# A change to a kernel

A Trainium2 kernel in Tile. Each change is traced through the code before it is run; then its result is given, and at the end why.

## The inputs

From the reference program:

~~~python
D_MODEL = 2048
BATCH = 1
SEQ = 1024
DEPTH = 1
D_MIX = D_MODEL
RWKV_W = D_MIX // 2
HGRN_W = D_MIX - RWKV_W
RWKV_HEAD = 64
RWKV_HEADS = RWKV_W // RWKV_HEAD
HGRN_EXPAND = 128
HGRN_HEADS = HGRN_W // HGRN_EXPAND
HGRN_DV = HGRN_W // HGRN_HEADS
DECAY_LORA = 96
A_LORA = 96
CHUNK = 64
NORM_EPS = 1e-6
LNX_EPS = 64e-5
N_RWKV_COLS = 4 * RWKV_W + DECAY_LORA + A_LORA
N_HGRN_COLS = 4 * HGRN_W
N_IN = N_RWKV_COLS + N_HGRN_COLS
kernel_name = "hymba_rwkv7_hgrn2_layer"
_first_inputs = setup_inputs
_narrow_inputs = setup_inputs
_drawn_inputs = setup_inputs
def setup_inputs(seed: int = 0) -> dict:
    key = jax.random.key(seed)
    ks = jax.random.split(key, 20)
    f32 = jnp.float32
    nrm = lambda k, s, sc: (jax.random.normal(k, s, f32) * sc)
    return {
        "x": nrm(ks[0], (BATCH, SEQ, D_MODEL), 1.0),
        "norm_g": 1.0 + nrm(ks[1], (DEPTH, D_MODEL), 0.02),
        "w_in": nrm(ks[2], (DEPTH, D_MODEL, N_IN), D_MODEL ** -0.5),
        "mu": jax.random.uniform(ks[3], (DEPTH, N_RWKV_COLS), f32, 0.0, 1.0),
        "w0": jax.random.uniform(ks[4], (DEPTH, RWKV_W), f32, -4.0, 0.0),
        "w2": nrm(ks[5], (DEPTH, DECAY_LORA, RWKV_W), 0.1),
        "a0": nrm(ks[6], (DEPTH, RWKV_W), 0.1),
        "a2": nrm(ks[7], (DEPTH, A_LORA, RWKV_W), 0.1),
        "k_k": 0.85 + nrm(ks[8], (DEPTH, RWKV_W), 0.02),
        "k_a": 1.0 + nrm(ks[9], (DEPTH, RWKV_W), 0.02),
        "r_k": nrm(ks[10], (DEPTH, RWKV_HEADS, RWKV_HEAD), 0.1),
        "lnx_w": 1.0 + nrm(ks[11], (DEPTH, RWKV_W), 0.02),
        "lnx_b": nrm(ks[12], (DEPTH, RWKV_W), 0.01),
        "hgrn_norm_g": 1.0 + nrm(ks[13], (DEPTH, HGRN_W), 0.02),
        "lb_param": nrm(ks[14], (DEPTH + 1, HGRN_W), 0.1),
        "w_out": nrm(ks[15], (DEPTH, D_MIX, D_MODEL), D_MIX ** -0.5),
        "final_g": 1.0 + nrm(ks[16], (D_MODEL,), 0.02),
    }
def setup_inputs(seed=0):
    import zlib
    import numpy as np
    out = dict(_first_inputs(seed))
    spreads = {}
    factors = {'a0': 4.554,
     'k_k': 8.0,
     'k_a': 8.0,
     'lnx_w': 8.0,
     'lnx_b': 8.0,
     'hgrn_norm_g': 7.459,
     'final_g': 2.899}
    for name, (base, spread) in spreads.items():
        noise = np.random.default_rng([zlib.crc32(name.encode()), seed]).standard_normal(out[name].shape)
        drawn = base * np.exp(spread * noise) if base else spread * noise
        out[name] = __import__('jax').numpy.asarray(drawn.astype(out[name].dtype))
    for name, factor in factors.items():
        out[name] = (out[name] * factor).astype(out[name].dtype)
    return out
def setup_inputs(seed=0):
    out = dict(_narrow_inputs(seed))
    wider = {'k_k': 11.39,
     'k_a': 3.76,
     'lnx_w': 5.09,
     'lnx_b': 10.34,
     'hgrn_norm_g': 4.25,
     'final_g': 3.26}
    for name, times in wider.items():
        mean = out[name].mean()
        out[name] = (mean + times * (out[name] - mean)).astype(out[name].dtype)
    return out
def setup_inputs(seed=0):
    import zlib
    import numpy as np
    out = dict(_drawn_inputs(seed))
    spreads = {}
    factors = {}
    for name, (base, spread) in spreads.items():
        noise = np.random.default_rng([zlib.crc32(name.encode()), seed]).standard_normal(out[name].shape)
        drawn = base * np.exp(spread * noise) if base else spread * noise
        out[name] = __import__('jax').numpy.asarray(drawn.astype(out[name].dtype))
    for name, factor in factors.items():
        out[name] = (out[name] * factor).astype(out[name].dtype)
    return out
~~~

## The kernel

This version passes the check below. Parts that the changes do not touch are left out, as marked.

~~~python
# ... lines 1 to 4 stand in the diff
import concourse.tile as tile
from concourse import mybir
F32 = mybir.dt.float32
F32R = mybir.dt.float32r
U8 = mybir.dt.uint8
AF = mybir.ActivationFunctionType
ALU = mybir.AluOpType
AX = mybir.AxisListType
P = 128
T = 1024
D = 2048
W = 1024
HT = 512
NK = D // P
NP = 8
LORA = 96
KS = 8
# ... lines 22 to 30 left out
CID, CBU, CPB, CPK, CBO, CO2, CRS, CIQ, NCST = 0, 128, 256, 512, 768, 896, 898, 1410, 1666
LEVELS = (1, 2, 4, 8, 16, 32)
def shape_constants():
# ... lines 34 to 36 left out
    hs, ss = (p // 32) % 2, 32 * (p // 64) + p % 32
    c[:, CBU : CBU + P] = hs[:, None] == (p // 64)[None, :]
    t = np.arange(64)
    for base, s in ((CPB, ss), (CPK, p % 64)):
        le = s[:, None] <= t[None, :]
        lt = s[:, None] < t[None, :]
        c[:, base : base + 256] = np.concatenate([le, lt, lt, le], axis=1)
    c[:, CBO : CBO + P] = (p // 64)[:, None] == (p // 64)[None, :]
    c[:, CO2 : CO2 + 2] = (p // 64)[:, None] == np.arange(2)[None, :]
    c[:, CRS : CRS + HT] = (np.arange(HT) % 64 != 0)[None, :]
# ... lines 47 to 53 stand in the diff
        lo = 2 * b * (u // b)
        m[:, P + 64 * l : P + 64 * (l + 1)] = (p[:, None] >= lo) & (p[:, None] < lo + b)
    return c, m
# ... lines 57 to 62 stand in the diff
    def constants(self, cst, msk, vecs):
        nc, cp = self.nc, self.cp
        self.cst = cp.tile([P, CIQ], F32, name="cst")
        self.csrc = cst
        self.msk = cp.tile([P, P + 64 * len(LEVELS)], U8, name="msk")
# ... lines 68 to 74 stand in the diff
        v = self.vec
        self.omu = cp.tile([P, 34], F32, name="omu")
        nc.vector.tensor_scalar(self.omu[:, 0:32], v[:, VMU : VMU + 32], -1.0, 1.0, op0=ALU.mult, op1=ALU.add)
        nc.vector.tensor_scalar(self.omu[:, 32:34], v[:, VMWD : VMWD + 2], -1.0, 1.0, op0=ALU.mult, op1=ALU.add)
        self.hw0 = cp.tile([P, NP], F32, name="hw0")
        self.ha0 = cp.tile([P, NP], F32, name="ha0")
        self.hka = cp.tile([P, NP], F32, name="hka")
        self.oka = cp.tile([P, NP], F32, name="oka")
        self.hhn = cp.tile([P, NP], F32, name="hhn")
        for dst, off in ((self.hw0, VW0), (self.ha0, VA0), (self.hka, VKA), (self.hhn, VHN)):
# ... lines 85 to 95 left out
        lb = cp.tile([P, NP], F32, name="lb")
        nc.vector.tensor_tensor(lb, e[:, 0, :], mx, op=ALU.mult)
        self.fm = cp.tile([P, NP], F32, name="fm")
        self.fc = cp.tile([P, NP], F32, name="fc")
        nc.vector.tensor_scalar(self.fm, lb, -0.5, 0.5, op0=ALU.mult, op1=ALU.add)
        nc.vector.tensor_tensor(self.fc, lb, self.fm, op=ALU.add)
    def scan_state(self, ctx):
# ... lines 103 to 110 stand in the diff
        self.Bb = sp.tile([P, 8, P], F32, name="Bb")
        self.Kb = sp.tile([P, 8, P], F32, name="Kb")
        self.Vt = sp.tile([P, 8, P], F32, name="Vt")
# ... lines 114 to 120 stand in the diff
        return self.ps.tile([P, 512], F32, name=tag, tag=tag, bufs=bufs)
    def pg(self):
        return self.psum("g", 2)
    def pm(self):
        return self.psum("m", 3)
    def pc(self):
# ... lines 127 to 135 stand in the diff
            nc.gpsimd.tensor_copy(self.carry[:rows, col : col + 1], s[:rows, HT : HT + 1])
        else:
            nc.gpsimd.tensor_copy(s[:rows, 0:1], self.carry[:rows, col : col + 1])
        nc.vector.scalar_tensor_tensor(
            dst, ps[:rows, :], self.omu[:rows, col : col + 1], s[:rows, 0:HT], op0=ALU.mult, op1=ALU.add
        )
# ... lines 142 to 148 stand in the diff
            nc.scalar.activation(th, t, AF.Tanh, scale=0.5)
            nc.vector.scalar_tensor_tensor(t, th, 1.0, t, op0=ALU.add, op1=ALU.mult)
        return t
    def hgrn_evac(self, which, i, ps):
        nc = self.nc
        if which == 0:
            th = self.tmp("th", 2)
            nc.scalar.activation(th, ps, AF.Tanh, scale=0.5)
            f = self.tmp("hf")
            nc.vector.tensor_scalar(
                f, th, self.fm[:, i : i + 1], self.fc[:, i : i + 1], op0=ALU.mult, op1=ALU.add
            )
            k = self.tmp("hk")
            nc.vector.tensor_scalar(k, f, -1.0, 1.0, op0=ALU.mult, op1=ALU.add)
            return f, k
        if which == 1:
            q = self.sp.tile([P, 4, 192], F32, name="hq", tag="hq")
            nc.scalar.copy(q[:, :, 0:P], ps.rearrange("p (c t) -> p c t", c=4))
            return q
        if which == 2:
            v = self.tmp("hv")
            nc.scalar.copy(v, ps)
            return v
        th = self.tmp("th", 2)
        nc.scalar.activation(th, ps, AF.Tanh, scale=0.5)
        g = self.tmp("hg")
        nc.vector.scalar_tensor_tensor(g, th, 1.0, ps, op0=ALU.add, op1=ALU.mult)
        return g
    def hgrn_scan(self, i, half, f, k, q, v, g, y):
        nc, ident = self.nc, self.ident
        nch = 4
        cs = [slice(c * P, (c + 1) * P) for c in range(nch)]
        pt = self.pm()
        for c in range(nch):
            nc.tensor.transpose(pt[:, cs[c]], v[:, cs[c]], ident)
        vt = self.tmp("hvt")
        nc.scalar.copy(vt, pt)
        qp = self.tmp("hqp")
        nc.vector.tensor_tensor(
# ... lines 188 to 195 stand in the diff
            plv = pl[:, 0:384].rearrange("p (c n) -> p c n", c=2)
            for c in (0, 1):
                nc.tensor.matmul(plv[:, c, :], lhsT=k[:, cs[c0 + c]], rhs=q[:, c0 + c, :], start=True, stop=True)
            nc.vector.copy_predicated(
                AT[:, c0 : c0 + 2, :], self.msk[:, 0:P].unsqueeze(1).broadcast_to([P, 2, P]), plv[:, :, 0:P]
            )
            nc.vector.copy_predicated(
                AT[:, c0 : c0 + 2, :].rearrange("p c (u e) -> p c u e", e=2)[:, :, :, 1],
# ... lines 204 to 208 left out
        for l in range(1, 8):
# ... lines 210 to 215 left out
            nc.vector.tensor_tensor(
                kv[:, :, 0, :], kv[:, :, 0, :], tv[:, :, 1:2].broadcast_to([P, n, h]), op=ALU.mult
            )
            nc.vector.tensor_tensor(
                qv[:, :, 1, :], qv[:, :, 1, :], tv[:, :, 0:1].broadcast_to([P, n, h]), op=ALU.mult
            )
# ... lines 222 to 229 stand in the diff
            rows = P if b < 64 else 64
            for c in range(nch):
                nc.tensor.matmul(
                    pl[:rows, c * 64 : (c + 1) * 64],
                    lhsT=k[:, c * P : c * P + rows],
# ... lines 235 to 248 left out
        pk = self.pm()
        for c in range(nch):
            nc.tensor.transpose(pk[:, cs[c]], k[:, cs[c]], ident)
        kt = self.tmp("hkt", tag="hq")
        nc.scalar.copy(kt, pk)
        yield
        yield
# ... lines 256 to 265 stand in the diff
            )
        yield
        yield
        po = self.pm()
# ... lines 270 to 276 stand in the diff
            nc.scalar.activation(sq[:, cs[c]], po[:, cs[c]], AF.Square, accum_out=ss[:, c : c + 1])
        nc.gpsimd.tensor_scalar(ss[:, 0:nch], ss[:, 0:nch], 1.0 / P, NORM_EPS, op0=ALU.mult, op1=ALU.add)
        nc.gpsimd.tensor_tensor(ss[:, 4 : 4 + nch], ss[:, 0:nch], self.mhalf[:, 0:nch], op=ALU.pow)
        yield
# ... lines 281 to 283 left out
        on = self.tmp("on", tag="hv")
        for c in range(nch):
            nc.scalar.activation(on[:, cs[c]], po[:, cs[c]], AF.Copy, scale=ss[:, 4 + c : 5 + c])
        yield
        yield
        pt = self.pm()
        for c in range(nch):
# ... lines 291 to 297 stand in the diff
        col = slice(i * P, (i + 1) * P)
# ... lines 299 to 306 stand in the diff
        nc.scalar.activation(ksq, kk, AF.Square)
        yield
        yield
        yield
        pz = self.pm()
        nc.tensor.matmul(pz, lhsT=wa[:, 0, :], rhs=thwd, start=True, stop=True)
        thw = self.tmp("th", 2)
        nc.scalar.activation(thw, pz, AF.Tanh, scale=0.5, bias=one(self.hw0))
# ... lines 315 to 319 left out
        nc.scalar.activation(Em, G, AF.Exp, scale=0.5 * C0)
# ... lines 321 to 324 left out
        nc.scalar.activation(tha, pz, AF.Tanh, scale=0.5, bias=one(self.ha0))
# ... lines 326 to 352 left out
        nc.vector.scalar_tensor_tensor(ab, tha, 1.0, kk, op0=ALU.add, op1=ALU.mult)
        yield
        for h in (0, 1):
            hp = slice(64 * h, 64 * h + 64)
            nc.vector.tensor_tensor(
                Bb.rearrange("p c (b h t) -> p c b h t", b=2, h=2)[hp, :, :, h, :],
                ab.rearrange("p (c b t) -> p c b t", b=2, t=32)[hp],
                Em.rearrange("p (c b t) -> p c b t", b=2, t=32)[hp],
                op=ALU.mult,
            )
            yield
        nc.vector.tensor_tensor(AR[:, :, 0:4:3, :], par(r), Ev[:, :, :, 1:65], op=ALU.mult)
# ... lines 365 to 370 stand in the diff
            for c in range(4 * q, 4 * q + 4):
                nc.tensor.matmul(
                    pp[:, (c % 4) * P : (c % 4 + 1) * P], lhsT=Bb[:, c, :],
                    rhs=AR[:, c // 2, 2 * (c % 2) : 2 * (c % 2) + 2, :], start=True, stop=True,
                )
            for c in range(4 * q, 4 * q + 4):
                nc.vector.scalar_tensor_tensor(
                    PB[:, c, :], pp[:, (c % 4) * P : (c % 4 + 1) * P], D2[:, c : c + 1],
# ... lines 379 to 397 stand in the diff
            yield
        for q in (0, 1):
            pt = self.pm()
            for c in range(4 * q, 4 * q + 4):
                nc.tensor.transpose(pt[0:64, (c % 4) * P : (c % 4 + 1) * P], v[:, 64 * c : 64 * c + 64], ident)
            for h in (0, 1):
                nc.scalar.copy(
                    Vt[64 * h : 64 * h + 64, 4 * q : 4 * q + 4, 64 * h : 64 * h + 64],
# ... lines 406 to 440 left out
        for q in (0, 1):
            pt = self.pm()
# ... lines 443 to 447 left out
        for t in range(1, 32):
            w = sp.tile([P, 8, 32], F32, name="Xw")
            nc.vector.tensor_tensor(
                w[:, :, 0 : t + 1], X[:, :, 0 : t + 1],
                L[:, 0 : t + 1, t].unsqueeze(1).broadcast_to([P, 8, t + 1]), op=ALU.mult,
            )
# ... lines 454 to 467 stand in the diff
        for b in (0, 1):
# ... lines 469 to 477 stand in the diff
            pt = self.pm()
            for c in range(4 * q, 4 * q + 4):
                nc.tensor.transpose(pt[:, (c % 4) * P : (c % 4 + 1) * P], Bb[:, c, :], ident)
            for c in range(4 * q, 4 * q + 4):
                nc.scalar.activation(
                    Bt[:, c, :], pt[:, (c % 4) * P : (c % 4 + 1) * P], AF.Copy, scale=D2[:, c : c + 1]
# ... lines 484 to 486 left out
        for _ in range(XWAIT):
# ... lines 488 to 502 left out
        for c in range(8):
            nc.tensor.matmul(
                p2[0:32, 64 * c : 64 * c + 64], lhsT=Y1[:, c, :], rhs=self.Xh[:, c, :], start=True, stop=True
            )
        for e in (0, 1):
            nc.scalar.copy(
                TT[64 * (1 - e) : 64 * (1 - e) + 32, e::2, 64:P],
                p2[0:32, :].rearrange("p (j e t) -> p j e t", e=2, t=64)[:, :, e, :],
# ... lines 511 to 517 stand in the diff
            wc = Ep[:, c, 64:65]
            ps = self.pc()
            nc.tensor.matmul(ps[:, 0:P], lhsT=PK[:, c, :], rhs=Vt[:, c, :], start=True, stop=False)
            nc.tensor.matmul(ps[:, 0:P], lhsT=AR[:, c // 2, 2 * e : 2 * e + 2, :], rhs=S, start=False, stop=True)
            R = sp.tile([P, P], F32, name="R", bufs=2)
            nc.vector.tensor_copy(R, ps[:, 0:P])
            SW = sp.tile([P, P], F32, name="SW", bufs=2)
            nc.scalar.activation(SW, S, AF.Copy, scale=wc)
            yield
            pu = self.pc()
            nc.tensor.matmul(pu[:, 0:P], lhsT=TT[:, c, :], rhs=R, start=True, stop=True)
            U = sp.tile([P, P], F32, name="U", bufs=2)
            nc.vector.tensor_tensor(U, pu[:, 0:P], cst[:, CBU : CBU + P], op=ALU.mult)
            pq = self.pc()
            nc.tensor.matmul(pq[:, 0:P], lhsT=Kt[:, c, :], rhs=Vt[:, c, :], start=True, stop=False)
            yield
            nc.tensor.matmul(pq[:, 0:P], lhsT=Bt[:, c, :], rhs=U, start=False, stop=True)
            nc.vector.scalar_tensor_tensor(S, pq[:, 0:P], wc, SW, op0=ALU.mult, op1=ALU.add)
# ... lines 536 to 541 stand in the diff
        nc.gpsimd.tensor_scalar_mul(st[:, 0, :], st[:, 0, :], 1.0 / 64)
        yield
        yield
        nc.vector.tensor_tensor(Yg, Yg, st[:, 0, :].unsqueeze(2).broadcast_to([P, 8, 64]), op=ALU.subtract)
        sq = self.tmp("th", 2)
        nc.scalar.activation(sq, Y.rearrange("p j n -> p (j n)"), AF.Square)
# ... lines 548 to 555 left out
        nc.vector.tensor_tensor(Yg, Yg, st[:, 2, :].unsqueeze(2).broadcast_to([P, 8, 64]), op=ALU.mult)
        yield
        yield
        pt = self.pm()
        for j in range(4):
            nc.tensor.transpose(pt[:, j * P : (j + 1) * P], Y[:, j, :], ident)
# ... lines 562 to 568 stand in the diff
        nc.vector.tensor_tensor(lo, src, hi.bitcast(F32), op=ALU.subtract)
    def weights(self, blocks):
        self.blocks, self.block, self.edge = blocks, 0, 0
        self.raws, self.parts = [], []
    def feed(self, part):
        nc, wp = self.nc, self.wp
        per, end = NK // KH, len(self.blocks) * (NK // KH)
        ahead = min(part + DAHEAD, max(part, self.edge) + SAHEAD - 1, end)
        while len(self.raws) * (KS // KH) < ahead:
            w, col, n = self.blocks[len(self.raws) // (NK // KS)]
            kb = len(self.raws) % (NK // KS)
            raw = wp.tile([P, KS, P], F32, name="raw", bufs=RAWB)
            nc.sync.dma_start(
                out=raw[:, :, 0:n],
                in_=w[kb * KS * P : (kb + 1) * KS * P, col : col + n].rearrange("(k p) c -> p k c", p=P),
            )
            self.raws.append(raw)
        while len(self.parts) < min(part + SAHEAD, end):
            m = len(self.parts)
            n = self.blocks[m // per][2]
            raw = self.raws[m // (KS // KH)]
            k0 = (m % (KS // KH)) * KH
            hi = wp.tile([P, KH, P], F32R, name="whi", bufs=WB)
# ... lines 592 to 598 stand in the diff
        for m in range(NK // KH):
            part = self.block * (NK // KH) + m
            self.feed(part)
            hi, lo = self.parts[part]
            for k in range(KH):
                kk = m * KH + k
                x = xs[kk]
                nc.tensor.matmul(ps[0:n, :], lhsT=hi[:, k, 0:n], rhs=x[:, 0, :], start=kk == 0, stop=False)
                nc.tensor.matmul(ps[0:n, :], lhsT=hi[:, k, 0:n], rhs=x[:, 1, :], start=False, stop=False)
                nc.tensor.matmul(ps[0:n, :], lhsT=lo[:, k, 0:n], rhs=x[:, 0, :], start=False, stop=kk == NK - 1)
# ... lines 609 to 615 stand in the diff
        self.evac = lambda: evac(ps)
    def step(self):
        for lane in list(self.scans):
            todo = self.scans[lane]
            if next(todo[0], self) is self:
                todo.pop(0)
# ... lines 622 to 628 stand in the diff
        nc.gpsimd.tensor_tensor(ss, ss, self.mhalf[:, 0:n], op=ALU.pow)
# ... lines 630 to 725 stand in the diff
        ctx.enter_context(tc.manual_schedule())
# ... lines 727 to 747 stand in the diff
                    L.shifted(lora["w"], ps, 32, L.vec[:, VMWD : VMWD + 1], half, LORA)
                    nc.scalar.activation(lora["w"], lora["w"], AF.Tanh)
# ... lines 750 to 803 stand in the diff
        b = np.asarray(b).reshape(-1)
        if b.size == LORA:
            b = np.concatenate([b, np.zeros(P - LORA, b.dtype)])
        cols.append(b.reshape(-1, P).T)
    return np.ascontiguousarray(np.concatenate(cols, axis=1))
def kernel(x, norm_g, w_in, mu, w0, w2, a0, a2, k_k, k_a, r_k, lnx_w, lnx_b, hgrn_norm_g, lb_param, w_out, final_g):
    import concourse.bacc as bacc
# ... lines 811 to 815 left out
    cst, msk = shape_constants()
# ... lines 817 to 830 left out
    aps = [nc.dram_tensor(f"in_{n}", a.shape, mybir.dt.from_np(a.dtype), kind="ExternalInput").ap() for n, a in ins.items()]
    aps.append(nc.dram_tensor("out", (T, D), F32, kind="ExternalOutput").ap())
# ... lines 833 to 836 left out
~~~

## The check

Each version is built for the chip and then run in the instruction-level simulator with its race detector on. The run must end, and the outputs must be finite and agree with the reference within bounds. A version can fail by a data race, a semaphore race, a deadlock, NaN or inf, wrong values, a read of memory that it has not written, or a refusal by the build. The simulator fills memory that was never written with NaN and refuses most reads of bytes that still belong to an earlier tile. Tile gives a tile its slot at its first write; tiles of one tag take their slots in the order in which the code first writes them, while other ready work may be reordered; a deadlock over slots is found when the kernel is built.

## Change 1, to the kernel above

~~~diff
--- before.py
+++ after.py
@@ -1,4 +1,5 @@
 import math
+from functools import partial
 from contextlib import ExitStack
 import numpy as np
 import concourse.bass as bass
@@ -47,7 +48,7 @@
     q = p // 32
     iq = np.arange(8)[None, :, None] + 8 * q[:, None, None] == np.arange(32)[None, None, :]
     c[:, CIQ : CIQ + 256] = iq.reshape(P, 256)
-    m = np.zeros((P, P + 64 * len(LEVELS)), np.uint8)
+    m = np.zeros((P, P + 64 * len(LEVELS)), np.float32)
     m[:, :P] = np.eye(P)
     u = np.arange(64)
     for l, b in enumerate(LEVELS):
@@ -57,6 +58,7 @@
 class Layer:
     def __init__(self, ctx, tc):
         self.tc, self.nc = tc, tc.nc
+        self.sq = getattr(self.nc, "gpsimd")
         self.cp = ctx.enter_context(tc.tile_pool(name="const", bufs=1))
         self.ps = ctx.enter_context(tc.tile_pool(name="ps", bufs=1, space=bass.MemoryType.PSUM))
         self.dr = ctx.enter_context(tc.tile_pool(name="dr", bufs=1, space=bass.MemoryType.DRAM))
@@ -68,7 +70,7 @@
         self.vec = cp.tile([P, NVEC], F32, name="vec")
         nc.sync.dma_start(out=self.vec, in_=vecs)
         nc.sync.dma_start(out=self.cst, in_=cst[:, 0:CIQ])
-        nc.sync.dma_start(out=self.msk, in_=msk)
+        self.msrc = msk
         self.ident = self.cst[:, CID : CID + P]
         self.mhalf = cp.tile([P, 8], F32, name="mhalf")
         nc.vector.memset(self.mhalf, -0.5)
@@ -103,8 +105,11 @@
         nc = self.nc
         self.sp = ctx.enter_context(self.tc.tile_pool(name="scan", bufs=1))
         sp = self.sp
-        self.S = sp.tile([P, NP, P], F32, name="S")
-        self.HS = sp.tile([P, NP, P], F32, name="HS")
+        mf = sp.tile([P, P + 64 * len(LEVELS)], F32, name="mf", tag="PB")
+        nc.sync.dma_start(out=mf, in_=self.msrc)
+        nc.gpsimd.tensor_copy(self.msk, mf)
+        self.rstate = [self.dr.tile([P, P], F32, name=f"rstate{i}") for i in range(NP)]
+        self.hstate = [self.dr.tile([P, P], F32, name=f"hstate{i}") for i in range(NP)]
         self.carry = sp.tile([P, 34], F32, name="carry")
         self.AT = sp.tile([P, 4, P], F32, name="AT")
         self.Ep = sp.tile([P, 8, 65], F32, name="Ep")
@@ -114,7 +119,7 @@
         self.TT = sp.tile([P, 8, P], F32, name="TT")
         self.Pb = sp.tile([64, 8, 64], F32, name="Pb")
         self.Xh = sp.tile([64, 8, 64], F32, name="Xh")
-        for t in (self.S, self.HS, self.AT, self.Bb, self.Kb, self.Vt, self.TT, self.Pb, self.Xh):
+        for t in (self.AT, self.Bb, self.Kb, self.Vt, self.TT, self.Pb, self.Xh):
             nc.gpsimd.memset(t, 0.0)
         nc.gpsimd.memset(self.Ep[:, :, 0:1], 1.0)
     def psum(self, tag, bufs):
@@ -127,9 +132,11 @@
         return self.psum("c", 3)
     def tmp(self, name, bufs=1, n=HT, parts=P, tag=None):
         return self.sp.tile([parts, n], F32, name=name, tag=tag or name, bufs=bufs)
+    def col_tile(self, name):
+        return self.ap.tile([P, HT + 1], F32, name=name, tag="a", bufs=AB)
     def shifted(self, dst, ps, col, mu, half, rows=P):
         nc = self.nc
-        s = self.tmp("shift", 2, HT + 1)
+        s = self.col_tile("shift")
         nc.scalar.activation(s[:rows, 1:], ps[:rows, :], AF.Copy, scale=mu[:rows])
         if half == 0:
             nc.gpsimd.memset(s[:rows, 0:1], 0.0)
@@ -142,7 +149,7 @@
     def rwkv_evac(self, which, i, half, ps):
         nc = self.nc
         mu = self.vec[:, VMU + 8 * which + i : VMU + 8 * which + i + 1]
-        t = self.tmp(("r_", "k_", "v_", "g_")[which], (1, 1, 1, 2)[which])
+        t = self.col_tile(("r_", "k_", "v_", "g_")[which])[:, 0:HT]
         self.shifted(t, ps, 8 * which + i, mu, half)
         if which == 3:
             th = self.tmp("th", 2)
@@ -188,8 +195,8 @@
             qp.rearrange("p (c t) -> p c t", c=nch), q[:, :, 0:P], f.rearrange("p (c t) -> p c t", c=nch), op=ALU.mult
         )
         nc.scalar.copy(q[:, :, P:192], qp.rearrange("p (c u e) -> p c u e", c=nch, e=2)[:, :, :, 1])
-        yield
-        yield
+        for _ in range(HW0):
+            yield
         AT = self.AT
         for c0 in (0, 2):
             pl = self.pm()
@@ -222,8 +229,8 @@
             nt = self.sp.tile([P, n], F32, name=f"tot{b}")
             nc.vector.tensor_tensor(nt, tv[:, :, 0], tv[:, :, 1], op=ALU.mult)
             tot = nt
-            yield
-            yield
+            for _ in range(HW1):
+                yield
             if b == P:
                 break
             pl = self.pm()
@@ -256,10 +263,12 @@
         psu = self.pm()
         for c in range(nch):
             nc.tensor.matmul(psu[:, cs[c]], lhsT=kt[:, cs[c]], rhs=vt[:, cs[c]], start=True, stop=True)
-        st = self.sp.tile([P, 3, P], F32, name="hst")
-        S0 = self.HS[:, i, :]
-        s3 = self.sp.tile([P, P], F32, name="hs3")
-        states = [S0, st[:, 0, :], st[:, 1, :], st[:, 2, :], s3]
+        st = self.sp.tile([P, 5, P], F32, name="hst")
+        states = [st[:, c, :] for c in range(5)]
+        if half == 0:
+            nc.gpsimd.memset(states[0], 0.0)
+        else:
+            self.sq.dma_start(out=states[0], in_=self.hstate[i])
         for c in range(nch):
             nc.vector.scalar_tensor_tensor(
                 states[c + 1], states[c], tot[:, c : c + 1], psu[:, cs[c]], op0=ALU.mult, op1=ALU.add
@@ -270,7 +279,8 @@
         for c in range(nch):
             nc.tensor.matmul(po[:, cs[c]], lhsT=AT[:, c, :], rhs=vt[:, cs[c]], start=True, stop=False)
             nc.tensor.matmul(po[:, cs[c]], lhsT=qp[:, cs[c]], rhs=states[c], start=False, stop=True)
-        nc.gpsimd.tensor_copy(S0, s3)
+        if half == 0:
+            self.sq.dma_start(out=self.hstate[i], in_=states[4])
         ss = self.tmp("hss", 1, 8)
         sq = self.tmp("th", 2)
         for c in range(nch):
@@ -291,7 +301,7 @@
             nc.tensor.transpose(pt[:, cs[c]], on[:, cs[c]], ident)
         yt = self.tmp("yt", tag="hf")
         nc.vector.scalar_tensor_tensor(yt, pt, self.hhn[:, i : i + 1], g, op0=ALU.mult, op1=ALU.mult)
-        nc.sync.dma_start(out=y, in_=yt)
+        self.sq.dma_start(out=y, in_=yt)
     def rwkv_scan(self, i, half, r, k, v, g, thwd, adm, w2, a2, lsc, xsc, y):
         nc, sp, ident, cst = self.nc, self.sp, self.ident, self.cst
         Ep, Bb, Kb, Vt, TT = self.Ep, self.Bb, self.Kb, self.Vt, self.TT
@@ -299,8 +309,13 @@
         one = lambda tile_, off=0: tile_[:, off + i : off + i + 1]
         ch = lambda x: x.rearrange("p (c t) -> p c t", t=64)
         wa = sp.tile([LORA, 2, P], F32, name="wa")
-        nc.sync.dma_start(out=wa[:, 0, :], in_=w2[:, col])
-        nc.sync.dma_start(out=wa[:, 1, :], in_=a2[:, col])
+        self.sq.dma_start(out=wa[:, 0, :], in_=w2[:, col])
+        self.sq.dma_start(out=wa[:, 1, :], in_=a2[:, col])
+        S = sp.tile([P, P], F32, name="S", bufs=2)
+        if half == 0:
+            nc.gpsimd.memset(S, 0.0)
+        else:
+            self.sq.dma_start(out=S, in_=self.rstate[i])
         kk = self.tmp("kk")
         nc.scalar.activation(kk, k, AF.Copy, scale=one(self.vec, VKK))
         ksq = self.tmp("ksq")
@@ -365,6 +380,8 @@
         yield
         PB = sp.tile([P, 8, P], F32, name="PB")
         PBv = PB.rearrange("p (j e) t -> p j (e t)", e=2)
+        for _ in range(PW):
+            yield
         for q in (0, 1):
             yield
             pp = self.pm()
@@ -379,19 +396,22 @@
                     cst[:, CPB + (c % 2) * P : CPB + (c % 2 + 1) * P], op0=ALU.mult, op1=ALU.mult,
                 )
         yield
+        q_ = self.sq
         for b in (0, 1):
             for h in (0, 1):
                 rows = slice(64 * b + 32 * h, 64 * b + 32 * h + 32)
                 for e in (0, 1):
-                    nc.sync.dma_start(
+                    q_.dma_start(
                         out=lsc[b, e::2, h, :, :].rearrange("j s t -> s j t"),
                         in_=PBv[rows, :, 64 + 64 * e + 32 * b : 96 + 64 * e + 32 * b],
                     )
         L = sp.tile([P, 32, 32], F32, name="L")
-        for q in range(4):
-            nc.sync.dma_start(out=L[32 * q : 32 * q + 32], in_=lsc.rearrange("b c h s t -> (b c h) s t"))
+        q_.dma_start(
+            out=L.rearrange("p s t -> p (s t)"),
+            in_=lsc.rearrange("b c h s t -> (b c h) (s t)").unsqueeze(0).broadcast_to([4, 32, 1024]),
+        )
         X = sp.tile([P, 8, 32], F32, name="X")
-        nc.sync.dma_start(out=X.rearrange("p j t -> p (j t)"), in_=self.csrc[:, CIQ : CIQ + 256])
+        self.sq.dma_start(out=X.rearrange("p j t -> p (j t)"), in_=self.csrc[:, CIQ : CIQ + 256])
         for h in (0, 1):
             hp = slice(64 * h, 64 * h + 64)
             nc.vector.tensor_tensor(Kb[hp, :, 64 * h : 64 * h + 64], ch(km)[hp], ch(Em)[hp], op=ALU.mult)
@@ -454,14 +474,13 @@
             nc.vector.tensor_reduce(X[:, :, t : t + 1], w[:, :, 0 : t + 1], axis=AX.X, op=ALU.add)
             if t % SUB == SUB - 1:
                 yield
-        for q in range(4):
-            nc.sync.dma_start(
-                out=xsc.rearrange("b c h s t -> (b c h) s t")[:, 8 * q : 8 * q + 8, :], in_=X[32 * q : 32 * q + 32]
-            )
+        q_.dma_start(
+            out=xsc.rearrange("b c h (q s) t -> q (b c h) (s t)", q=4), in_=X.rearrange("p s t -> p (s t)")
+        )
         Xl = sp.tile([64, 8, 32], F32, name="Xl", tag="X")
+        q_.dma_start(out=Xl, in_=xsc[0].rearrange("c h s t -> (h s) c t"))
         for h in (0, 1):
-            nc.sync.dma_start(out=Xl[32 * h : 32 * h + 32], in_=xsc[0, :, h].rearrange("c s t -> s c t"))
-            nc.sync.dma_start(
+            q_.dma_start(
                 out=self.Xh[32 * h : 32 * h + 32, :, 32 * h : 32 * h + 32],
                 in_=xsc[1, :, h].rearrange("c s t -> s c t"),
             )
@@ -469,9 +488,9 @@
             for e in (0, 1):
                 ab0 = 64 * (1 - e) + 32 * b
                 for h in (0, 1):
-                    nc.sync.dma_start(
+                    q_.dma_start(
                         out=TT[ab0 : ab0 + 32, e::2, 64 * b + 32 * h : 64 * b + 32 * h + 32],
-                        in_=xsc[b, e::2, h].rearrange("c s t -> s c t"),
+                        in_=xsc[b, e::2, h].rearrange("j s t -> s j t"),
                     )
         Bt = sp.tile([P, 8, P], F32, name="Bt", tag="L")
         for q in (0, 1):
@@ -511,7 +530,6 @@
             )
         yield
         Y = sp.tile([P, 4, P], F32, name="Y", tag="kk")
-        S = self.S[:, i, :]
         for c in range(8):
             e = c % 2
             yr = slice(64 * e, 64 * e + 64)
@@ -536,6 +554,8 @@
             nc.tensor.matmul(ps[:, P : 2 * P], lhsT=PB[:, c, :], rhs=U, start=True, stop=True)
             nc.vector.tensor_tensor(Y[yr, c // 2, :], ps[yr, P : 2 * P], R[yr, :], op=ALU.add)
             yield
+        if half == 0:
+            self.sq.dma_start(out=self.rstate[i], in_=S)
         Yg = Y.rearrange("p j (h n) -> p (j h) n", h=2)
         st = self.sp.tile([P, 3, 8], F32, name="gn")
         nc.vector.tensor_reduce(st[:, 0, :].unsqueeze(2), Yg, axis=AX.X, op=ALU.add)
@@ -562,7 +582,7 @@
         yt = self.tmp("yt", tag="ksq")
         nc.vector.scalar_tensor_tensor(yt, pt, one(self.vec, VLW), bv, op0=ALU.mult, op1=ALU.add)
         nc.vector.scalar_tensor_tensor(yt, yt, 0.5, g, op0=ALU.mult, op1=ALU.mult)
-        nc.sync.dma_start(out=y, in_=yt)
+        self.sq.dma_start(out=y, in_=yt)
     def split(self, hi, lo, src):
         nc = self.nc
         nc.scalar.copy(hi, src)
@@ -592,7 +612,7 @@
             lo = wp.tile([P, KH, P], F32R, name="wlo", bufs=WB)
             self.split(hi[:, :, 0:n], lo[:, :, 0:n], raw[:, k0 : k0 + KH, 0:n])
             self.parts.append((hi, lo))
-    def gemm(self, xs, evac):
+    def gemm(self, xs, evac, refill=None):
         nc = self.nc
         n = self.blocks[self.block][2]
         ps = self.pg()
@@ -609,7 +629,11 @@
                 if kk == EVAC and self.evac:
                     self.evac()
                     self.evac = None
+                if refill and kk:
+                    next(refill)
                 self.step()
+        if refill:
+            next(refill)
         self.block += 1
         if self.evac:
             self.evac()
@@ -622,7 +646,16 @@
                 if not todo:
                     del self.scans[lane]
     def queue(self, lane, scan):
-        self.scans.setdefault(lane, []).append(scan)
+        where = self.held if self.hold and lane == "out" else self.scans
+        where.setdefault(lane, []).append(scan)
+    def release(self):
+        for lane, todo in self.held.items():
+            self.scans.setdefault(lane, []).extend(todo)
+        self.held = {}
+    def flush(self):
+        if self.evac:
+            self.evac()
+        self.evac = None
     def rstd(self, ss, n, count):
         nc = self.nc
         nc.gpsimd.tensor_scalar(ss, ss, 1.0 / count, NORM_EPS, op0=ALU.mult, op1=ALU.add)
@@ -630,96 +663,150 @@
     def x_slots(self):
         return [self.xp.tile([P, 2, HT], F32R, name="xs", tag="xs", bufs=NK) for _ in range(NK)]
     def prep(self, x, ng, half):
-        nc, wp = self.nc, self.wp
+        nc, tc = self.nc, self.tc
         xv = x[half * HT : (half + 1) * HT, :].rearrange("(a p) d -> p a d", p=P)
-        ss = self.cp.tile([P, 2, 4], F32, name="xss", bufs=2)
-        for a in range(4):
-            for b in range(2):
-                xr = wp.tile([P, KS * P], F32, name="raw", tag="raw", bufs=RAWB)
-                nc.sync.dma_start(out=xr, in_=xv[:, a, b * KS * P : (b + 1) * KS * P])
-                nc.scalar.activation(xr, xr, AF.Square, accum_out=ss[:, b, a : a + 1])
-                self.step()
-        rs = self.cp.tile([P, 4], F32, name="xrs", bufs=2)
-        nc.gpsimd.tensor_tensor(rs, ss[:, 0, :], ss[:, 1, :], op=ALU.add)
-        self.rstd(rs, 4, D)
+        ss = self.cp.tile([P, 4, 2], F32, name="xss")
+        rs = self.cp.tile([P, 4], F32, name="xrs")
         xs = self.x_slots()
-        for k2 in range(NK // 2):
-            xr = wp.tile([P, 4, 2 * P], F32, name="raw", tag="raw", bufs=RAWB)
-            nc.sync.dma_start(out=xr, in_=xv[:, :, k2 * 2 * P : (k2 + 1) * 2 * P])
-            nc.vector.tensor_tensor(xr, xr, rs.unsqueeze(2).broadcast_to([P, 4, 2 * P]), op=ALU.mult)
-            for j in range(2):
-                k = 2 * k2 + j
+        with tc.tile_pool(name="x", bufs=1) as xp:
+            xr = xp.tile([P, 4, D], F32, name="xr")
+            sq = xp.tile([P, 2, D // 2], F32, name="sq")
+            for a in range(4):
+                for b in range(2):
+                    nc.sync.dma_start(
+                        out=xr[:, a, b * D // 2 : (b + 1) * D // 2], in_=xv[:, a, b * D // 2 : (b + 1) * D // 2]
+                    )
+            for a in range(4):
+                nc.scalar.activation(sq[:, 0, :], xr[:, a, 0 : D // 2], AF.Square, accum_out=ss[:, a, 0:1])
+                xb = xr[:, a, D // 2 :]
+                nc.vector.scalar_tensor_tensor(
+                    sq[:, 1, :], xb, 1.0, xb, op0=ALU.mult, op1=ALU.mult, accum_out=ss[:, a, 1:2]
+                )
+                nc.gpsimd.tensor_tensor(rs[:, a : a + 1], ss[:, a, 0:1], ss[:, a, 1:2], op=ALU.add)
+                self.rstd(rs[:, a : a + 1], 1, D)
+            for a in range(4):
+                if a % 2:
+                    nc.scalar.activation(xr[:, a, :], xr[:, a, :], AF.Copy, scale=rs[:, a : a + 1])
+                else:
+                    nc.vector.tensor_scalar_mul(xr[:, a, :], xr[:, a, :], rs[:, a : a + 1])
+            for k in range(NK):
                 pt = self.pm()
                 for a in range(4):
-                    nc.tensor.transpose(pt[:, a * P : (a + 1) * P], xr[:, a, j * P : (j + 1) * P], self.ident)
+                    nc.tensor.transpose(pt[:, a * P : (a + 1) * P], xr[:, a, k * P : (k + 1) * P], self.ident)
                 g = ng[:, k : k + 1]
                 nc.scalar.activation(xs[k][:, 0, :], pt, AF.Copy, scale=g)
                 nc.vector.scalar_tensor_tensor(
                     xs[k][:, 1, :], pt, g, xs[k][:, 0, :].bitcast(F32), op0=ALU.mult, op1=ALU.subtract
                 )
-                self.step()
+                if k == KH:
+                    self.feed(0)
         return xs
-    def mixed(self, ysc, half):
-        nc, wp = self.nc, self.wp
-        xs = self.x_slots()
-        for k2 in range(NK // 2):
-            yr = wp.tile([P, 2, HT], F32, name="raw", tag="raw", bufs=RAWB)
-            nc.sync.dma_start(
-                out=yr, in_=ysc[2 * k2 : 2 * k2 + 2, :, half * HT : (half + 1) * HT].rearrange("k p t -> p k t")
-            )
-            for j in range(2):
-                self.split(xs[2 * k2 + j][:, 0, :], xs[2 * k2 + j][:, 1, :], yr[:, j, :])
-        return xs
-    def out_evac(self, op, h, ss, fg, j, ps):
+    def prep_ahead(self, x, ng, half, dst):
         nc = self.nc
-        ot = op.tile([P, HT], F32, name="ot", bufs=2)
-        nc.scalar.copy(ot, ps)
-        def rest():
+        xv = x[half * HT : (half + 1) * HT, :].rearrange("(a p) d -> p a d", p=P)
+        ss = self.cp.tile([P, 4, 4], F32, name="xsa")
+        for a in range(4):
+            for b in range(4):
+                xr = self.col_tile("xr")[:, 0:HT]
+                nc.sync.dma_start(out=xr, in_=xv[:, a, b * HT : (b + 1) * HT])
+                for _ in range(LW):
+                    yield
+                nc.scalar.activation(xr, xr, AF.Square, accum_out=ss[:, b, a : a + 1])
+                yield
+        rs = self.cp.tile([P, 4], F32, name="xra")
+        nc.vector.tensor_reduce(rs.unsqueeze(2), ss.rearrange("p b a -> p a b"), axis=AX.X, op=ALU.add)
+        self.rstd(rs, 4, D)
+        for k in range(NK):
+            xr = self.col_tile("xr")[:, 0:HT].rearrange("p (a d) -> p a d", a=4)
+            nc.sync.dma_start(out=xr, in_=xv[:, :, k * P : (k + 1) * P])
+            for _ in range(LW):
+                yield
+            nc.vector.tensor_tensor(xr, xr, rs.unsqueeze(2).broadcast_to([P, 4, P]), op=ALU.mult)
             yield
             yield
             pt = self.pm()
             for a in range(4):
-                nc.tensor.transpose(pt[:, a * P : (a + 1) * P], ot[:, a * P : (a + 1) * P], self.ident)
-            hv = h[:, :, j * P : (j + 1) * P]
-            nc.vector.tensor_tensor(hv, hv, pt.rearrange("p (a c) -> p a c", a=4), op=ALU.add)
-            if j % 4 == 3:
+                nc.tensor.transpose(pt[:, a * P : (a + 1) * P], xr[:, a, :], self.ident)
+            xt = self.tmp("th", 2)
+            nc.scalar.activation(xt, pt, AF.Copy, scale=ng[:, k : k + 1])
+            self.sq.dma_start(out=dst[k], in_=xt)
+            yield
+    def refill(self, src, xs):
+        nc, wp = self.nc, self.wp
+        got = []
+        for k in range(NK):
+            while len(got) < min(k + YB, NK):
+                t = wp.tile([P, HT], F32, name="yr", bufs=YB)
+                nc.sync.dma_start(out=t, in_=src[len(got)])
+                got.append(t)
+            x = self.xp.tile([P, 2, HT], F32R, name="xs", tag="xs", bufs=NK)
+            self.split(x[:, 0, :], x[:, 1, :], got[k])
+            xs.append(x)
+            yield
+    def out_evac(self, j, ps):
+        nc = self.nc
+        ot = self.col_tile("ot")[:, 0:HT]
+        nc.scalar.copy(ot, ps)
+        self.queue("out", self.out_rows(j, ot))
+    def out_rows(self, j, ot):
+        nc, h, ss, fg = self.nc, self.h, self.hss, self.fg
+        for _ in range(OW):
+            yield
+        pt = self.pm()
+        for a in range(4):
+            nc.tensor.transpose(pt[:, a * P : (a + 1) * P], ot[:, a * P : (a + 1) * P], self.ident)
+        hv = h[:, :, j * P : (j + 1) * P]
+        nc.vector.tensor_tensor(hv, hv, pt.rearrange("p (a c) -> p a c", a=4), op=ALU.add)
+        if j % 4 == 3:
+            yield
+            for a in range(4):
+                sq = self.op.tile([P, HT], F32, name="sq", bufs=2)
+                hc = h[:, a, (j - 3) * P : (j + 1) * P]
+                nc.scalar.activation(sq, hc, AF.Square, accum_out=ss[:, j // 4, a : a + 1])
+                nc.vector.tensor_tensor(hc, hc, fg[:, (j - 3) * P : (j + 1) * P], op=ALU.mult)
                 yield
-                for a in range(4):
-                    sq = op.tile([P, HT], F32, name="sq", bufs=2)
-                    hc = h[:, a, (j - 3) * P : (j + 1) * P]
-                    nc.scalar.activation(sq, hc, AF.Square, accum_out=ss[:, j // 4, a : a + 1])
-                    nc.vector.tensor_tensor(hc, hc, fg[:, (j - 3) * P : (j + 1) * P], op=ALU.mult)
-                    yield
-        self.queue("out", rest())
-    def out_proj(self, op, x, xs, fg, out, half):
-        nc = self.nc
-        rows = slice(half * HT, (half + 1) * HT)
-        h = op.tile([P, 4, D], F32, name="h")
-        nc.sync.dma_start(out=h, in_=x[rows, :].rearrange("(a p) d -> p a d", p=P))
-        ss = op.tile([P, 4, 4], F32, name="hss")
-        for j in range(NK):
-            self.gemm(xs, lambda ps, j=j: self.out_evac(op, h, ss, fg, j, ps))
-        def finish():
-            rs = op.tile([P, 4], F32, name="hrs")
-            nc.vector.tensor_reduce(rs.unsqueeze(2), ss.rearrange("p j a -> p a j"), axis=AX.X, op=ALU.add)
-            self.rstd(rs, 4, D)
-            yield
-            for a in range(4):
-                if a % 2:
-                    nc.scalar.activation(h[:, a, :], h[:, a, :], AF.Copy, scale=rs[:, a : a + 1])
-                else:
-                    nc.vector.tensor_scalar_mul(h[:, a, :], h[:, a, :], rs[:, a : a + 1])
-                nc.sync.dma_start(out=out[rows, :][a * P : (a + 1) * P, :], in_=h[:, a, :])
-                yield
-        self.after = finish()
+    def out_start(self, x, half):
+        nc, op = self.nc, self.op
+        self.h = op.tile([P, 4, D], F32, name="h", bufs=2)
+        for j in range(4):
+            cols = slice(j * HT, (j + 1) * HT)
+            nc.sync.dma_start(
+                out=self.h[:, :, cols],
+                in_=x[half * HT : (half + 1) * HT, cols].rearrange("(a p) d -> p a d", p=P),
+            )
+            yield
+        self.hss = op.tile([P, 4, 4], F32, name="oss", bufs=2)
+    def out_finish(self, out, half):
+        nc, h, ss = self.nc, self.h, self.hss
+        yield
+        rs = self.op.tile([P, 4], F32, name="hrs")
+        nc.vector.tensor_reduce(rs.unsqueeze(2), ss.rearrange("p j a -> p a j"), axis=AX.X, op=ALU.add)
+        self.rstd(rs, 4, D)
+        yield
+        for a in range(4):
+            if a % 2:
+                nc.scalar.activation(h[:, a, :], h[:, a, :], AF.Copy, scale=rs[:, a : a + 1])
+            else:
+                nc.vector.tensor_scalar_mul(h[:, a, :], h[:, a, :], rs[:, a : a + 1])
+            nc.sync.dma_start(out=out[half * HT + a * P : half * HT + (a + 1) * P, :], in_=h[:, a, :])
+            yield
 RAWB = 3
 WB = 4
 KH = 4
 DAHEAD = 8
-SAHEAD = 4
+SAHEAD = 3
 EVAC = 1
 SUB = 1
 XWAIT = 8
+HW0 = 6
+PW = 3
+OW = 3
+LW = 6
+HW1 = 2
+AB = 7
+YB = 3
+OPEN = 4
+AHEAD = 3
 def layer_kernel(tc, x, w_in, w2, a2, w_out, final_g, ng, vecs, cst, msk, out):
     nc = tc.nc
     with ExitStack() as ctx:
@@ -727,21 +814,23 @@
         L = Layer(ctx, tc)
         L.xp = ctx.enter_context(tc.tile_pool(name="xs", bufs=1))
         L.wp = ctx.enter_context(tc.tile_pool(name="w", bufs=1))
-        L.scans, L.evac = {}, None
+        L.scans, L.held, L.hold, L.evac = {}, {}, False, None
         ngt = L.cp.tile([P, NK], F32, name="ngt")
         nc.sync.dma_start(out=ngt, in_=ng)
         L.constants(cst, msk, vecs)
-        ysc = L.dr.tile([NK, P, T], F32, name="ysc")
+        ysc = [[L.dr.tile([P, HT], F32, name=f"y{h}_{j}") for j in range(NK)] for h in (0, 1)]
+        xsc = [L.dr.tile([P, HT], F32, name=f"x1_{k}") for k in range(NK)]
         half_blocks = [(w_in, WD0, LORA), (w_in, AD0, LORA)]
         for i in range(NP):
             half_blocks += [(w_in, o + i * P, P) for o in (K0, R0, V0, G0, HF0, HQ0, HI0, HG0)]
         L.weights(2 * half_blocks + 2 * [(w_out, j * P, P) for j in range(NK)])
+        L.ap = ctx.enter_context(tc.tile_pool(name="cols", bufs=1))
+        L.edge = len(L.blocks) * (NK // KH)
+        xs = L.prep(x, ngt, 0)
         with ExitStack() as sctx:
             L.scan_state(sctx)
             for half in (0, 1):
-                xs = L.prep(x, ngt, half)
-                L.edge = (half + 1) * len(half_blocks) * (NK // KH)
-                cols = slice(half * HT, (half + 1) * HT)
+                nxt = []
                 lora = {}
                 def wd(ps):
                     lora["w"] = L.tmp("thwd", 1, HT, LORA)
@@ -750,54 +839,56 @@
                 def ad(ps):
                     lora["a"] = L.tmp("adm", 1, HT, LORA)
                     L.shifted(lora["a"], ps, 33, L.vec[:, VMAD : VMAD + 1], half, LORA)
+                def rwkv(ps, which, i, half, got):
+                    got[which] = L.rwkv_evac(which, i, half, ps)
+                    if which == 3:
+                        lsc = L.dr.tile([2, 8, 2, 32, 32], F32, name="lsc", bufs=2)
+                        inv = L.dr.tile([2, 8, 2, 32, 32], F32, name="inv", bufs=2)
+                        args = (got[0], got[1], got[2], got[3], lora["w"], lora["a"], w2, a2, lsc, inv)
+                        L.queue("rwkv", L.rwkv_scan(i, half, *args, ysc[half][i]))
+                def hgrn(ps, which, i, half, got):
+                    got[which] = L.hgrn_evac(which, i, ps)
+                    if which == 3:
+                        args = (*got[0], got[1], got[2], got[3])
+                        L.queue("hgrn", L.hgrn_scan(i, half, *args, ysc[half][NP + i]))
                 L.gemm(xs, wd)
                 L.gemm(xs, ad)
                 for i in range(NP):
+                    if half == 0 and i == AHEAD:
+                        L.queue("prep", L.prep_ahead(x, ngt, 1, xsc))
                     got = {}
-                    def rwkv(ps, which, i=i, got=got):
-                        got[which] = L.rwkv_evac(which, i, half, ps)
-                        if which == 3:
-                            lsc = L.dr.tile([2, 8, 2, 32, 32], F32, name="lsc", bufs=2)
-                            xsc = L.dr.tile([2, 8, 2, 32, 32], F32, name="xsc", bufs=2)
-                            L.queue(
-                                "rwkv",
-                                L.rwkv_scan(
-                                    i, half, got[0], got[1], got[2], got[3], lora["w"], lora["a"],
-                                    w2, a2, lsc, xsc, ysc[i, :, cols],
-                                ),
-                            )
                     for which in (1, 0, 2, 3):
-                        L.gemm(xs, lambda ps, which=which, rwkv=rwkv: rwkv(ps, which))
-                    hgot = {}
-                    def hgrn(ps, which, i=i, got=hgot):
-                        got[which] = L.hgrn_evac(which, i, ps)
-                        if which == 3:
-                            L.queue(
-                                "hgrn",
-                                L.hgrn_scan(i, half, *got[0], got[1], got[2], got[3], ysc[NP + i, :, cols]),
-                            )
+                        L.gemm(xs, partial(rwkv, which=which, i=i, half=half, got=got))
+                    got = {}
                     for which in (0, 1, 2, 3):
-                        L.gemm(xs, lambda ps, which=which, hgrn=hgrn: hgrn(ps, which))
-                L.evac()
-                L.evac = None
-            xs = L.mixed(ysc, 0)
-            L.edge += NK * (NK // KH)
+                        last = i == NP - 1 and which == 3
+                        L.gemm(
+                            xs, partial(hgrn, which=which, i=i, half=half, got=got),
+                            L.refill(xsc if half == 0 else ysc[0], nxt) if last else None,
+                        )
+                xs = nxt
+            for j in range(OPEN):
+                L.hold = True
+                L.gemm(xs, partial(L.out_evac, j))
             while L.scans:
                 L.step()
-        with tc.tile_pool(name="op", bufs=1) as op:
-            fg = op.tile([P, D], F32, name="fg")
-            nc.sync.dma_start(out=fg, in_=final_g.partition_broadcast(P))
-            for half in (0, 1):
-                if half:
-                    xs = L.mixed(ysc, half)
-                    L.edge += NK * (NK // KH)
-                L.out_proj(op, x, xs, fg, out, half)
-                L.evac()
-                L.evac = None
-                while L.scans:
-                    L.step()
-                for _ in L.after:
-                    pass
+            L.hold = False
+        L.op = ctx.enter_context(tc.tile_pool(name="op", bufs=1))
+        L.fg = L.op.tile([P, D], F32, name="fg")
+        nc.sync.dma_start(out=L.fg, in_=final_g.partition_broadcast(P))
+        for half in (0, 1):
+            L.queue("out", L.out_start(x, half))
+            L.release()
+            nxt = []
+            for j in range(OPEN if half == 0 else 0, NK):
+                last = half == 0 and j == NK - 1
+                L.gemm(xs, partial(L.out_evac, j), L.refill(ysc[1], nxt) if last else None)
+            xs = nxt
+            L.flush()
+            L.queue("out", L.out_finish(out, half))
+            L.evac = None
+        while L.scans:
+            L.step()
 def pack(blocks):
     cols = []
     for b in blocks:
~~~

### Trace

1. Hunks in order.
- The `partial` import.
- `m` becomes float32, 512 columns.
- `self.sq` names the gpsimd queue.
- The mask DMA moves: `self.msrc`, then tile `mf` [128,512] on tag `PB`, then a gpsimd copy into U8 `msk`.
- `S` and `HS` leave SBUF for DRAM tiles `rstate`, `hstate`.
- `col_tile` [128,513] on tag `a`, 7 buffers, replaces `shift`, `r_`, `k_`, `v_`, `g_`; it also serves `xr` and `ot`.
- Yields `HW0`, `HW1`, `PW` are added.
- `hst` becomes [128,5,128].
- Scan DMAs move to gpsimd, and several are merged.
- `gemm` takes `refill`; `queue` and `release` handle the held lane; `flush` runs the pending evacuation.
- `prep` is rewritten; `prep_ahead`, `refill`, `out_rows`, `out_start`, `out_finish` are new. `SAHEAD` goes from 4 to 3.
- The driver is reordered: one DRAM tile per `y`, the evacuation flush between halves removed.

2. Mask. The sources are 0.0 and 1.0, so the copy to U8 is exact. `mf` is the first tile of tag `PB`; the scan's `PB` [128,8,128] fixes the slot at 4096 bytes, above the 2048 needed. `self.msk` is written before any scan is queued, and its readers are `copy_predicated` in the scans. Closed by `nc.gpsimd.tensor_copy(self.msk, mf)`.

3. Recurrent state. Half 0: `nc.gpsimd.memset(S, 0.0)`; after eight chunks, `rstate[i]` is stored. Half 1 loads it at the start of the same head. The rwkv lane is a list served from its head, so head i of half 0 is traced before head i of half 1. Two DMAs on one queue are not ordered by the queue, as the Trainium skill on DMA says; a completion wait is needed. Both accesses name the same DRAM tile, so the dependency tracker supplies it. HGRN: `states[0]` is zeroed or loaded, `states[4]` stored; `states[1..4]` are written by the chain before `po` reads `states[0..3]`. No uninitialised read.

4. Merged DMAs. `L`: destination partition 32q+r, 1024 values; source [4,32,1024] with step 0 over q. Iteration order matches the four former copies, 131072 elements each side. `X` store: partition 32q+r carries 8*32=256 values, destination q, r, (s t), with row s=8q+s'; this equals the old `8 * q : 8 * q + 8`. The SBUF side keeps partitions in dim 0, and the blocking is on the DRAM side, as the skill on DMA demands. `Xl`: `(h s)` merges because the h step is 1024 and s is 32 steps of 32. The shapes differ in rank ([128,1024] against [4,32,1024]); would the builder object? No printed rule or unseen line settles it; element counts agree. This stays a residual risk.

5. Weight stream with `SAHEAD` 3, `RAWB` 3, `WB` 4. `feed(0)`: ahead=8, so raws 0 to 3; raw 3 needs raw 0 free, meaning parts 0 and 1 split, and parts 0,1,2 are split in this call. `feed(1)`: raw 4 needs raw 1 (parts 2,3); part 3 is split here. `feed(3)`: raw 5 needs raw 2 (parts 4,5); part 5 is split here. In general odd p issues raw (p+7)/2, needing parts through p+2, exactly the last one split. `whi` for part p+2 takes part p-2's slot, whose matmuls are already traced. No cycle on the sync queue, though with no margin.

6. `refill`. At kk=1 of the last gemm, x tile 0 replaces old tile 0, last read at kk=0. At kk=15 tile 14 comes in; the trailing `next(refill)` makes tile 15. That is 16 calls for 16 yields, so no StopIteration. `yr`: loads 0,1,2 at k=0, load 3 at k=1 after tile 0 was split. Slots hold.

7. Is `x1_k` written before `refill` reads it? `prep_ahead` is queued at i=3 and takes 16*7+16*9=256 steps; heads 3 to 7 give 5*128=640. For `ysc[0]`, half 0's last scans have all of half 1 to finish. For `ysc[1]`, `while L.scans: L.step()` drains before the out gemm 15. All writers come first.

8. Tag `a`, 7 slots. Each rwkv evacuation writes `shift` first, then the result; `shift` dies at once. While scan i runs, g_i may remain until the final `yt`. Then k', r', v' arrive, and at the G' evacuation `shift` and g': 1+3+2=6. `prep_ahead` holds one `xr` at a time: the next is written only after the Square or the transposes of the former. Peak 7, equal to `AB`. Could k, r or v of head i also be alive? K' is evacuated about 80 steps after scan i starts; k, r and v feed work before the 31-step `X` loop, so they have been read. Could scan i outlast 128 steps? The printed yields come to roughly 90 including the loop's 31, `XWAIT` 8, `PW` 3 and 24 for chunks; some lines are left out. It fits unless those add some forty.

9. `ot` slots. During `OPEN` the evacuations of j=0,1,2 are held; with g_7 that is four slots. j=3 evacuates in gemm 4, after `hold` is False. `out_start` is queued ahead of the released rows, so `self.h` and `self.hss` exist when `out_rows` first runs. `out_finish(0)` runs before `out_start(1)` in the same lane and captures `h` then. `L.op` exists before any of these start. Two `h` buffers cover the overlap.

10. Late binding. `partial(..., half=half, got=got)` fixes the arguments; `got` is rebound but each partial keeps its dict. `wd` and `ad` fire one gemm later, within the same half. The last hgrn evacuation crosses the half with its own `half`. `thwd` of half 1 is rewritten about 96 steps after scan 7 is queued; that scan reads it after its first few yields, once scan 6 has ended.

11. HGRN pacing: queued 80 steps before the next `hf` write; `HW0` 6, seven levels at 2, and the rest give some 35. `th` (2 slots) gains `xt`, written and stored without a yield; overlap with `tha` depends on lines left out.

12. PSUM stays 2+3+3=8 banks; `prep_ahead` and `out_rows` use `pm` and finish with it in one step.

13. Space. Final phase: `xs` 65536, `w` 12288+16384+6144=34816, `a` about 14560, `op` about 78000, constants about 7500: near 200500 of about 212,800. `prep` adds 40 KiB before the scan pool opens. The scan phase drops `S`, `HS`, `shift` and four column tags (about 22 KiB) and gains about 22 KiB; its total cannot be formed.

14. Operands: `scalar_tensor_tensor` with `accum_out` on SBUF is vector work; no gpsimd operand is PSUM; DMAs on gpsimd neither transpose nor touch PSUM.

15. Weighing: no certain fault. The riskiest new access is an `xr` write on tag `a` from the sync queue, where an eighth live tile would stall the weight loads behind it and give a deadlock; the one-at-a-time `xr` in `prep_ahead` together with `AB = 7` closes it. The forecast is a pass, with a slot deadlock next.

Verdict before the run: it passes the check (chance of passing: 76 in 100).

### Result

The version passed the check.

## Why change 1 passed

A near version deadlocked:

~~~text
DeadlockException: Deadlock detected!
Tile raw_334 (needed by I-335, InstDMACopy from kernel.py::599) is waiting for a slot of tag 'raw' (without tag= or offset=, a tile's tag is its name) of pool 'w' (bufs=3); all of that tag's slots are held by raw_224, raw_226, raw_268.
Tile whi_302 (needed by I-304, InstTensorCopy from kernel.py::586) is waiting for a slot of tag 'whi' (without tag= or offset=, a tile's tag is its name) of pool 'w' (bufs=4); all of that tag's slots are held by whi_228, whi_232, whi_236, whi_270.
[cut]
~~~

From that version to this one (the hunks that bear on the fault; 3 others are left out):

~~~diff
--- before.py
+++ after.py
@@ -697,6 +699,6 @@
                     xs[k][:, 1, :], pt, g, xs[k][:, 0, :].bitcast(F32), op0=ALU.mult, op1=ALU.subtract
                 )
-                if k % KH == 0:
-                    self.feed(k // KH)
+                if k == KH:
+                    self.feed(0)
         return xs
     def prep_ahead(self, x, ng, half, dst):
~~~

The tightest place is the weight stream while `prep` runs. `feed(part)` splits the parts below `part + SAHEAD`, but `whi` has `WB` = 4 slots, and only the matmuls in `gemm` release them. The passing lines are `if k == KH:` and `self.feed(0)`: `prep` splits parts 0, 1 and 2. In `gemm`, `feed(1)` adds part 3. `feed(2)` adds part 4 in part 0's slot, whose matmuls stand earlier in the code.

The near version ran `self.feed(k // KH)` at k = 0, 4, 8 and 12. At k = 8, `feed(2)` asks for part 4 before any `gemm` matmul. The message fits: `whi_302` is the fifth tile, and `whi_228`, `whi_232`, `whi_236`, `whi_270` are parts 0 to 3. `feed(3)` asks for raw 5, `raw_334`; its slot belongs to raw 2, which holds parts 4 and 5, so it waits on the same split.

The cycle is likely this: the waiting split is followed on the scalar engine by the remaining `xs` copies. The later transposes need those copies to free the three `m` banks, and part 0's matmuls follow the transposes. The message names slots, not these pairs. The slot counts come from the code and the message. The build found the deadlock, so no program reached a chip.

The trace in hindsight. The forecast was right. Step 5 decided it: `feed(0)` splits parts 0, 1, 2, and part p+2 takes part p-2's slot, "whose matmuls are already traced". It assumed one `feed` per `gemm` part and did not examine the call inside `prep`, where the near version broke; step 15 ranked tag `a` as riskiest instead.

Step 10 is false in "about 96 steps after scan 7 is queued". `thwd` is written in the `ad` gemm, five gemms after scan 7 is queued, which is 80 steps; 96 fits `adm`.

The pass settles for build and simulator step 4's doubt on differing ranks and the slot and scratch doubts of steps 8 and 11, which rested partly on left-out lines. It also shows that the scan phase fits, whose total step 13 could not form.

To carry over. When a prefetch that splits ahead into a fixed number of slots is also called from a phase before its consumers, count the tiles written there against the slots, since nothing traced so far releases them.
